# A change to a kernel

A Trainium2 kernel in raw Bass. Each change is traced through the code before it is run; then its result is given, and at the end why.

## The inputs

From the reference program:

~~~python
D_MODEL = 1024
BATCH = 1
SEQ = 256
DEPTH = 2
N_ATTN_HEADS = 8
HEAD_DIM = 64
ATTN_WIDTH = N_ATTN_HEADS * HEAD_DIM
CONV_WIDTH = D_MODEL - ATTN_WIDTH
CONV_GROUPS = 8
MIX_WIDTH = ATTN_WIDTH + CONV_WIDTH
CONV_KERNEL = 31
IDX_HEADS = 8
IDX_DIM = 64
TOPK_KEYS = 256
ROPE_THETA = 500000.0
ROPE_DIM = HEAD_DIM // 4
Q_BLOCK = 128
PEER_HEADS = 8
PEER_KEYS = 128
PEER_EXPERTS = PEER_KEYS * PEER_KEYS
PEER_QDIM = 256
PEER_TOPK = 16
PEER_BLOCK = 128
NORM_EPS = 1e-6
IN_SIZES = (ATTN_WIDTH, ATTN_WIDTH, ATTN_WIDTH, IDX_HEADS * IDX_DIM, IDX_DIM, IDX_HEADS, 2 * CONV_WIDTH)
IN_COLS = 3 * ATTN_WIDTH + IDX_HEADS * IDX_DIM + IDX_DIM + IDX_HEADS + 2 * CONV_WIDTH
kernel_name = "hymba_dsa_conformer_peer_trunk"
F32 = jnp.float32
_drawn_inputs = setup_inputs
def setup_inputs(seed: int = 0) -> dict:
    key = jax.random.key(seed)
    ks = jax.random.split(key, 24)
    n = jax.random.normal
    L, D = DEPTH, D_MODEL
    x = n(ks[0], (BATCH, SEQ, D), F32)
    c = n(ks[1], (BATCH, D), F32)
    positions = jnp.broadcast_to(jnp.arange(SEQ, dtype=jnp.int32)[None, :], (BATCH, SEQ))
    w_ada = n(ks[2], (L, D, 6 * D), F32) * (0.5 * D ** -0.5)
    b_ada = n(ks[3], (L, 6 * D), F32) * 0.02
    w_in = n(ks[4], (L, D, IN_COLS), F32) * D ** -0.5
    q_norm_g = 1.0 + 0.02 * n(ks[5], (L, HEAD_DIM), F32)
    k_norm_g = 1.0 + 0.02 * n(ks[6], (L, HEAD_DIM), F32)
    idx_k_ln_g = 1.0 + 0.02 * n(ks[7], (L, IDX_DIM), F32)
    idx_k_ln_b = 0.02 * n(ks[8], (L, IDX_DIM), F32)
    conv_dw = n(ks[9], (L, CONV_KERNEL, CONV_WIDTH), F32) * CONV_KERNEL ** -0.5
    conv_b = 0.02 * n(ks[10], (L, CONV_WIDTH), F32)
    conv_ln_g = 1.0 + 0.02 * n(ks[11], (L, CONV_WIDTH), F32)
    conv_ln_b = 0.02 * n(ks[12], (L, CONV_WIDTH), F32)
    out_g_attn = 1.0 + 0.02 * n(ks[13], (L, ATTN_WIDTH), F32)
    out_g_conv = 1.0 + 0.02 * n(ks[14], (L, CONV_WIDTH), F32)
    w_out = n(ks[15], (L, MIX_WIDTH, D), F32) * MIX_WIDTH ** -0.5
    peer_wq = n(ks[16], (L, D, PEER_HEADS * PEER_QDIM), F32) * D ** -0.5
    peer_sub_keys = n(ks[17], (L, PEER_HEADS, 2, PEER_KEYS, PEER_QDIM // 2), F32) * (PEER_QDIM // 2) ** -0.5
    peer_u = n(ks[18], (L, PEER_EXPERTS, D), F32) * D ** -0.5
    peer_v = n(ks[19], (L, PEER_EXPERTS, D), F32) * PEER_HEADS ** -0.5
    return {"x": x, "c": c, "positions": positions, "w_ada": w_ada, "b_ada": b_ada,
            "w_in": w_in, "q_norm_g": q_norm_g, "k_norm_g": k_norm_g,
            "idx_k_ln_g": idx_k_ln_g, "idx_k_ln_b": idx_k_ln_b, "conv_dw": conv_dw,
            "conv_b": conv_b, "conv_ln_g": conv_ln_g, "conv_ln_b": conv_ln_b,
            "out_g_attn": out_g_attn, "out_g_conv": out_g_conv, "w_out": w_out,
            "peer_wq": peer_wq, "peer_sub_keys": peer_sub_keys, "peer_u": peer_u,
            "peer_v": peer_v}
def setup_inputs(seed=0):
    import zlib
    import numpy as np
    out = dict(_drawn_inputs(seed))
    spreads = {}
    factors = {'q_norm_g': 6.37,
     'k_norm_g': 6.756,
     'idx_k_ln_g': 2.854,
     'idx_k_ln_b': 3.391,
     'conv_b': 3.435,
     'conv_ln_g': 4.477,
     'conv_ln_b': 4.922,
     'out_g_attn': 5.047,
     'out_g_conv': 4.95}
    for name, (base, spread) in spreads.items():
        noise = np.random.default_rng([zlib.crc32(name.encode()), seed]).standard_normal(out[name].shape)
        drawn = base * np.exp(spread * noise) if base else spread * noise
        out[name] = __import__('jax').numpy.asarray(drawn.astype(out[name].dtype))
    for name, factor in factors.items():
        out[name] = (out[name] * factor).astype(out[name].dtype)
    return out
~~~

## The kernel

This version passes the check below. Parts that the changes do not touch are left out, as marked.

~~~python
from contextlib import ExitStack
import numpy as np
import concourse.bass as bass
from concourse import mybir
F32 = mybir.dt.float32
I32 = mybir.dt.int32
U32 = mybir.dt.uint32
ALU = mybir.AluOpType
ACT = mybir.ActivationFunctionType
AX = mybir.AxisListType
P = 128
NORM_EPS = 1e-6
# ... lines 13 to 16 left out
RING = 4
WSLOTS = 4
SLOTS = 13
HB, YB = 4, 6
CONV_BANK, PV_BANK = 6, 7
PARTS = 4
class Chain:
# ... lines 24 to 26 left out
        self(ins, wait=False)
# ... lines 28 to 31 left out
    def __call__(self, ins, sem=None, wait=True):
# ... lines 33 to 36 left out
        if wait:
            self.eng.wait_ge(s, n)
CAND_ROWS = [(0, 0, 1, 16), (16, 1, 3, 8), (40, 4, 4, 4), (56, 8, 8, 1)]
NCAND = 64
# ... lines 41 to 59 stand in the diff
    steps, turn = [], None
# ... lines 61 to 68 left out
def plan():
    seq = []
    def block(*name):
        seq.append(("block", name))
    def job(*name):
        seq.append(("job", name))
    def ada(p, where):
        for kind, l, b in ada_steps(p, where):
            if kind == "ada":
                block("ada", l, b)
# ... lines 79 to 105 stand in the diff
                job("skT", p, n)
# ... lines 107 to 113 left out
        for q in range(2):
            job("mT", p, q)
# ... lines 116 to 121 stand in the diff
            job("h2T", p, q)
# ... lines 123 to 132 stand in the diff
    return seq
def trunk(nc, x, c, positions, w_ada, b_ada, w_in, q_norm_g, k_norm_g, idx_k_ln_g, idx_k_ln_b,
          conv_dw, conv_b, conv_ln_g, conv_ln_b, out_g_attn, out_g_conv, w_out, peer_wq,
          peer_sub_keys, peer_u, peer_v, out):
    _, T, D = x.shape
    L = w_ada.shape[0]
    DH = q_norm_g.shape[1]
    TAPS, CW = conv_dw.shape[1:]
    AW = out_g_attn.shape[1]
    NH = AW // DH
    NI = NH
    ROT = DH // 4
    HALF = ROT // 2
    KT = D // P
    CT = CW // P
# ... lines 148 to 163 left out
    use_at = {u: i for i, u in enumerate(uses)}
    first_halves = [u for u in uses if (u[0], 1) in use_at and u[1] == 0]
    half_count = {u: i + 1 for i, u in enumerate(first_halves)}
    with ExitStack() as ctx:
        def sb(name, shape, dt=F32):
            return ctx.enter_context(nc.sbuf_tensor(name, shape, dt))
        def sem(name):
            return ctx.enter_context(nc.semaphore(name))
        xs = sb("xs", [P, 2, D])
        rows = sb("rows", [P, SLOTS, D])
        wring = sb("wring", [P, WSLOTS, 4 * 512])
        g1 = sb("g1", [P, D])
        g2 = sb("g2", [P, D])
        ln_gb = sb("ln_gb", [P, 2, CW])
        hT = sb("hT", [P, KT, P])
        hb = sb("hb", [P, D])
        pj = sb("pj", [P, 26 * DH])
        vals = sb("vals", [P, 2, AW])
        kT = sb("kT", [P, 4, T])
        kiT = sb("kiT", [P, T])
        hc = sb("hc", [P, CT, TAPS - 1 + T])
        diag_eq = sb("diag_eq", [P, 2, 8, P])
        mixed_use = sb("mixed_use", [P, 8 * 512])
        bias = sb("bias", [P, T])
# ... lines 188 to 196 left out
        ident = sb("ident", [P, P])
# ... lines 198 to 200 left out
        ones = sb("ones", [1, P])
        gain_small = sb("gain_small", [P, 4, DH])
        rope = sb("rope", [P, 2, 2, HALF])
# ... lines 204 to 209 left out
        wis = sb("wis", [P, NI])
        rs = sb("rs", [P, 16])
        halfv = sb("halfv", [P, 16])
        newt = sb("newt", [P, 16])
        bn6 = sb("bn6", [P, 6])
        mv = sb("mv", [P, 2])
        m8 = sb("m8", [P, 8])
        negm = sb("negm", [P, 2, 4])
# ... lines 218 to 238 left out
        lg = part(0, 1024).rearrange("p (b n) -> p b n", b=2)
        ex = part(1024, 1024).rearrange("p (b n) -> p b n", b=2)
        pt = part(2048, 1024).rearrange("p (b n) -> p b n", b=2)
        qT = part(3072, 512).rearrange("p (j t) -> p j t", j=4)
        qiT = part(3584, 512).rearrange("p (j t) -> p j t", j=4)
        sc = part(0, 2048).rearrange("p (g n) -> p g n", g=16)
        qpT = part(2048, 2048).rearrange("p (g t) -> p g t", g=16)
        relu = lg
        score, work = ex[:, 0, 0:T], ex[:, 1, 0:T]
        rt = pt[:, 0, :].rearrange("p (b n) -> p b n", b=2)
        sig = pt[:, 1, :]
        pjh = pj[:, :].rearrange("p (h d) -> p h d", d=DH)
        diags = diag_eq
        eq = diag_eq[:, 0, 0:4, :].rearrange("p b n -> p (b n)")
        ps = ctx.enter_context(nc.psum_tensor("ps", [P, 8, 512], F32))
        full = [sem(f"bank{b}_full") for b in range(RING)]
        free = [sem(f"bank{b}_free") for b in range(RING)]
        w_landed = [sem(f"weights_landed{s}") for s in range(WSLOTS)]
        half_used = sem("half_used")
        x_landed = [sem(f"x_landed{t}") for t in range(2)]
        c_landed = sem("c_landed")
# ... lines 260 to 265 stand in the diff
        act_step = sem("act_step")
# ... lines 267 to 270 left out
        rope_ready = sem("rope_ready")
        rope_args = sem("rope_args")
        h_ready = sem("h_ready")
        hT_ready = sem("hT_ready")
        sig_ready = sem("sig_ready")
        glu_done = sem("glu_done")
        diag_ready = sem("diag_ready")
        diag_used = sem("diag_used")
        conv_full = sem("conv_full")
        conv_taken = sem("conv_taken")
        proj_ready = sem("proj_ready")
        idx_ready = sem("idx_ready")
        idxT_ready = sem("idxT_ready")
        relu_ready = sem("relu_ready")
        relu_used = sem("relu_used")
        qk_ready = sem("qk_ready")
        qkT_ready = sem("qkT_ready")
# ... lines 288 to 294 left out
        silu_in = sem("silu_in")
        silu_done = sem("silu_done")
# ... lines 297 to 305 left out
        sel_ready = sem("sel_ready")
# ... lines 307 to 316 left out
        def bank(name):
            n = job_at[name]
            return n % RING, n // RING + 1
        def wait_full(eng, name):
            b, n = bank(name)
            eng.wait_ge(full[b], n)
            return ps[:, b, :]
# ... lines 324 to 330 left out
        def wait_row(eng, n):
            eng.wait_ge(row_landed[n % SLOTS], 16 * (n // SLOTS + 1))
        def wait_slot_free(eng, n):
            if n >= SLOTS:
                p, i = divmod(n - SLOTS, 2 * P)
                if i < P:
# ... lines 337 to 342 stand in the diff
            eng.dma_start(cw_raw[0:TAPS, :], conv_dw[l]).then_inc(small_landed[l], 16)
            eng.dma_start(cw_raw[TAPS:TAPS + 1, :], conv_b[l:l + 1, :]).then_inc(small_landed[l], 16)
            eng.dma_start(g_raw[0:4, :], out_g_attn[l, :].rearrange("(k n) -> k n", k=4)).then_inc(small_landed[l], 16)
            eng.dma_start(g_raw[4:8, :], out_g_conv[l, :].rearrange("(k n) -> k n", k=4)).then_inc(small_landed[l], 16)
            eng.dma_start(ln_gb[:, 0, :], conv_ln_g[l, :].partition_broadcast(P)).then_inc(small_landed[l], 16)
            eng.dma_start(ln_gb[:, 1, :], conv_ln_b[l, :].partition_broadcast(P)).then_inc(small_landed[l], 16)
# ... lines 349 to 351 left out
        def _(sp):
# ... lines 353 to 365 left out
            done_small = False
            for i, (name, h) in enumerate(uses):
# ... lines 368 to 374 stand in the diff
                    small_loads(sp, 1)
                    done_small = True
# ... lines 377 to 398 left out
        def _(pool):
            seq_ = Chain(pool, pool_step)
            pool.dma_start(brow[:, :], b_ada.rearrange("l (b n) -> (l b) n", n=512)).then_inc(brow_landed, 16)
# ... lines 402 to 408 stand in the diff
            seq_(pool.affine_select(out=tri[:, :], in_=tri[:, :], compare_op=ALU.is_ge, fill=NEG,
# ... lines 410 to 413 left out
            for i, first in enumerate(cand_start):
                seq_(pool.memset(row_start[:, i:i + 1], float(first)))
# ... lines 416 to 422 stand in the diff
            for p in range(PARTS):
                for k in range(P):
                    if k % 32 == 0:
                        pool.wait_ge(sel_ready, 4 * p + k // 32 + 1)
# ... lines 427 to 440 left out
        def _(pe):
# ... lines 442 to 445 left out
            def half(name, h, k=4):
                if h == 0:
                    next_is("block", name)
                i = use_at[(name, h)]
                pe.wait_ge(w_landed[i % WSLOTS], 16 * (i // WSLOTS + 1))
                return wring[:, i % WSLOTS, :].rearrange("p (k n) -> p k n", k=k)
            def open_job(*name):
                next_is("job", name)
                b, n = bank(name)
                if n > 1:
                    pe.wait_ge(free[b], n - 1)
                return b, ps[:, b, :]
            def turn4(name, srcs):
                b, o = open_job(*name)
                for i, s in enumerate(srcs):
                    n = s.shape[0]
                    ins = pe.transpose(o[:, i * n:(i + 1) * n], s, ident[0:n, 0:n])
                ins.then_inc(full[b], 1)
# ... lines 464 to 502 left out
            def proj(name, lhs):
                w = half(name, 0)
                b, o = open_job(*name)
                for h in range(2):
                    if h:
                        w = half(name, 1)
                    for j in range(4):
                        ins = pe.matmul(o, lhs[:, 4 * h + j, :], w[:, j, :], start=h + j == 0, stop=4 * h + j == 7)
                    if h == 0:
                        ins.then_inc(half_used, 1)
                ins.then_inc(full[b], 1)
            def proj_turned(block, name, rhs):
                w = [half(block, 0), half(block, 1)]
                b, o = open_job(*name)
                for i in range(4):
                    for k in range(KT):
                        ins = pe.matmul(o[:, i * P:(i + 1) * P], w[k // 4][:, k % 4, i * P:(i + 1) * P], rhs[:, k, :],
                                        start=k == 0, stop=k == KT - 1)
                        if (i, k) == (3, 3):
                            ins.then_inc(half_used, 1)
                ins.then_inc(full[b], 1)
            def conv(p, pair):
# ... lines 525 to 530 stand in the diff
                for n in (2 * pair, 2 * pair + 1):
                    ct, i0, i1 = CONV_BATCH[n]
                    cols = slice(ct * P, (ct + 1) * P)
                    if i0 == 0:
                        pe.matmul(o[:, cols], ident[0:TAPS + 1, TAPS:TAPS + 1].to_broadcast([TAPS + 1, P]),
# ... lines 536 to 542 stand in the diff
                    pe.wait_ge(diag_used, 16 * (p + 1))
                    pe.sem_inc(conv_full, 1)
            v_done = [0]
            def v_to(p, upto):
# ... lines 547 to 557 left out
                                ins.then_inc(v_used, 1)
# ... lines 559 to 601 stand in the diff
                    for i, h in enumerate(heads):
                        r = (h % 2) * DH
                        ins = pe.matmul(o[:, i * nk:(i + 1) * nk], qT[r:r + DH, h // 2, :], kT[r:r + DH, h // 2, 0:nk],
                                        start=True, stop=True)
                    ins.then_inc(full[b], 1)
                def values(n):
                    _, heads, nk = HEAD_SETS[n]
# ... lines 609 to 614 left out
                    ins.then_inc(pv_full, 1)
# ... lines 616 to 642 stand in the diff
                for q in range(2):
                    turn4(("mT", p, q), [hb[:, (4 * q + i) * P:(4 * q + i + 1) * P] for i in range(4)])
# ... lines 645 to 650 stand in the diff
                pe.wait_ge(spread_ready, p + 1)
                if p:
                    pe.wait_ge(y_taken, p)
                if p + 1 < PARTS:
                    pe.wait_ge(conv_taken, p + 2)
                    pe.wait_ge(pv_taken, p + 2)
                v_done[0] = 0
            def second(p):
# ... lines 659 to 671 left out
                def subkeys(b_):
                    pe.wait_ge(qpT_ready, 4 * p + b_ + 1)
                    b, o = open_job("s", p, b_)
                    for i in range(4):
                        g = 4 * b_ + i
                        ins = pe.matmul(o[:, i * NK:(i + 1) * NK], qpT[:, g, :], skT[:, g, :], start=True, stop=True)
                    ins.then_inc(full[b], 1)
# ... lines 679 to 688 stand in the diff
                turn4(("eT", p), [expert[:, :]])
                v_to(p - 1, 32)
            stage_at = {}
            for where in STAGE_PLACES:
# ... lines 693 to 699 stand in the diff
            for p in range(PARTS):
# ... lines 701 to 709 left out
        def _(act):
            seq_ = Chain(act, act_step)
            n_stage = [0]
            def evac(name, dst, sem_done, src=None):
                o = wait_full(act, name)
                b, n = bank(name)
                act.copy(dst, o if src is None else src(o)).then_inc(free[b], 1)
                if sem_done is not None:
                    act.wait_ge(free[b], n)
                    act.sem_inc(sem_done, 1)
            def evac_scaled(name, q, sem_done, scale, shift=None):
                o = wait_full(act, name)
                b, n = bank(name)
                for i in range(4):
                    k = 4 * q + i
                    ins = act.activation(hT[:, k, :], o[:, i * P:(i + 1) * P], ACT.Identity,
                                         bias=0.0 if shift is None else shift[:, k:k + 1], scale=scale[:, k:k + 1])
# ... lines 727 to 733 stand in the diff
                    b, n = bank(name)
                    if kind == "adaT" and b_ in ROW_BLOCKS:
                        g, ready = (g1, g1_ready) if b_ < 6 else (g2, g2_ready)
                        act.copy(g[:, 512 * (b_ % 2):512 * (b_ % 2) + 512], o).then_inc(free[b], 1)
                        act.wait_ge(free[b], n)
                        act.sem_inc(ready, 1)
                    elif kind == "adaT":
                        act.copy(modcol[:, l, b_ // 2, 4 * (b_ % 2):4 * (b_ % 2) + 4], o[:, 0:P:32]).then_inc(free[b], 1)
                        act.wait_ge(free[b], n)
                    else:
                        act.copy(stages[:, n_stage[0] % 2, :], o[:, 0:P]).then_inc(free[b], 1)
# ... lines 745 to 817 stand in the diff
                    if n == ns[-1]:
                        ada(p, "S")
# ... lines 820 to 832 stand in the diff
                    evac_scaled(("h2T", p, q), q, h2T_ready, modcol[:, l, 4, :], modcol[:, l, 3, :])
                def scores(b_):
# ... lines 835 to 854 stand in the diff
                if p + 1 < PARTS:
# ... lines 856 to 861 left out
        def _(dve):
            seq_ = Chain(dve, dve_step)
            tt, ts, stt = dve.tensor_tensor, dve.tensor_scalar, dve.scalar_tensor_tensor
            def rsqrt(last, width):
                seq_(last)
                v, y, s = halfv[:, 0:width], rs[:, 0:width], newt[:, 0:width]
                seq_(ts(y.bitcast(I32), v.bitcast(I32), -0.5, SEED, ALU.mult, ALU.add))
                for _ in range(3):
                    if width == 1:
                        seq_(stt(s, y, v, y, ALU.mult, ALU.mult))
                    else:
                        seq_(tt(s, y, y, ALU.mult))
                        seq_(tt(s, s, v, ALU.mult))
                    seq_(stt(y, s, 1.5, y, ALU.subtract, ALU.mult))
            def give(ins, name):
                b, n = bank(name)
                ins.then_inc(free[b], 1)
                dve.wait_ge(free[b], n)
# ... lines 880 to 959 left out
            def first(p):
                l, t = divmod(p, 2)
                def more_dots(n):
                    dots_to(p - 1, dotted[0] + n)
# ... lines 964 to 966 left out
                else:
# ... lines 968 to 974 stand in the diff
                ki = pjh[:, 24, :]
# ... lines 976 to 981 left out
                if p == 0:
# ... lines 983 to 989 stand in the diff
                seq_(tt(sq, qk, qk, ALU.mult))
                seq_(dve.tensor_reduce(halfv[:, 0:16], sq, AX.X, ALU.add))
                rsqrt(ts(halfv[:, 0:16], halfv[:, 0:16], 0.5 / DH, 0.5 * NORM_EPS, ALU.mult, ALU.add), 16)
                seq_(tt(qk, qk, rs[:, 0:16].unsqueeze(2).to_broadcast([P, 16, DH]), ALU.mult))
# ... lines 994 to 1004 stand in the diff
                    name = ("S", l, n)
# ... lines 1006 to 1011 left out
# ... lines 1012 to 1043 stand in the diff
                seq_(tt(ha.rearrange("p (h d) -> p h d", d=DH), ps[:, PV_BANK, :].rearrange("p (h d) -> p h d", d=DH),
# ... lines 1045 to 1153 left out
            for p in range(PARTS):
# ... lines 1155 to 1159 left out
                coefficients(p)
# ... lines 1161 to 1167 stand in the diff
def kernel(**inputs):
# ... lines 1169 to 1180 left out
~~~

## The check

Each version is built for the chip and then run in the instruction-level simulator with its race detector on. The run must end, and the outputs must be finite and agree with the reference within bounds. A version can fail by a data race, a semaphore race, a deadlock, NaN or inf, wrong values, a read of memory that it has not written, or a refusal by the build. The simulator fills memory that was never written with NaN and refuses most reads of bytes that still belong to an earlier tile.

## Change 1, to the kernel above

~~~diff
--- before.py
+++ after.py
@@ -41,19 +41,19 @@
 CONV_BATCH = [(ct, i, min(i + 8, 31)) for ct in range(4) for i in range(0, 31, 8)]
 HEAD_SETS = [(0, (0, 2, 4, 6), 128), (0, (1, 3, 5, 7), 128),
              (1, (0, 2), 256), (1, (4, 6), 256), (1, (1, 3), 256), (1, (5, 7), 256)]
-FIRST_DOTS = (0, 10, 22, 34)
 CHUNKS = [(0, 1), (2, 3, 4, 5)]
 ROW_BLOCKS = (4, 5, 10, 11)
-CONV_BETWEEN = [((1, 2, 3), (4, 5), (6,), (7,)),
-                ((1,), (2,), (3,), (4,), (5,), (6,), (7,), ())]
+CONV_BETWEEN = [(1, 2, 3), (4, 5), (6,), (7,)]
+FIRST_DOTS = (0, 10, 22, 34)
 ADA = {
     (0, "pre"): [(0, 0), (0, 1), (0, 2), (0, 3)],
     (0, "S"): [(0, 4), (0, 5)],
     (0, "mix"): [(0, 6), (0, 7), (0, 8), (0, 9)],
-    (0, "qp1"): [(1, 0), (1, 1)],
-    (0, "qp2"): [(1, 2), (1, 3)],
-    (0, "tail"): [(1, 6), (1, 7), (1, 8), (1, 9), (0, 10), (0, 11)],
+    (0, "out"): [(1, 0), (1, 1)],
+    (0, "tail"): [(1, 2), (1, 3)],
+    (1, "S"): [(0, 10), (0, 11)],
     (2, "S"): [(1, 4), (1, 5)],
+    (2, "mix"): [(1, 6), (1, 7), (1, 8), (1, 9)],
     (3, "S"): [(1, 10), (1, 11)],
 }
 def ada_steps(p, where):
@@ -79,27 +79,39 @@
             job(kind, l, b)
     for p in range(PARTS):
         l, t = divmod(p, 2)
-        ada(p, "pre")
         if t == 0:
             job("wT", l)
+        ada(p, "pre")
         for q in range(2):
             job("hT", p, q)
-        for name in ("qi", "ki", "q", "k"):
-            block(name, p)
-            job(name, p)
-        job("iT", p)
-        job("kiT", p)
-        for n in CHUNKS[t]:
-            job("dot", l, n)
-        for name in ("cg", "ca"):
-            block(name, p)
-            job(name, p)
-        job("qT", p)
-        job("kT", p)
+        if p == 0:
+            for name in ("qi", "ki", "q", "k"):
+                block(name, p)
+                job(name, p)
+            job("iT", p)
+            job("kiT", p)
+            for n in CHUNKS[t]:
+                job("dot", l, n)
+            for name in ("cg", "ca"):
+                block(name, p)
+                job(name, p)
+            job("qT", p)
+            job("kT", p)
+        else:
+            for name in ("cg", "ca", "qi", "ki", "q", "k", "v"):
+                block(name, p)
+                job(name, p)
+            job("iT", p)
+            job("kiT", p)
+            for n in CHUNKS[t]:
+                job("dot", l, n)
+            job("qT", p)
+            job("kT", p)
         ns = CHUNKS[t]
         job("S", l, ns[0])
-        block("v", p)
-        job("v", p)
+        if p == 0:
+            block("v", p)
+            job("v", p)
         if t == 0:
             block("sk", p)
             for n in range(4):
@@ -116,6 +128,7 @@
         for b in range(2):
             block("out", p, b)
             job("out", p, b)
+        ada(p, "out")
         if p:
             job("coefT", p - 1)
         for q in range(2):
@@ -123,10 +136,12 @@
         for b in range(4):
             block("wq", p, b)
             job("qp", p, b)
-            if b:
+            if p == 0:
+                job("s", p, b)
+            elif b:
                 job("s", p, b - 1)
-                ada(p, f"qp{b}")
-        job("s", p, 3)
+        if p:
+            job("s", p, 3)
         ada(p, "tail")
         job("eT", p)
     job("coefT", PARTS - 1)
@@ -260,6 +275,7 @@
         pos_landed = sem("pos_landed")
         brow_landed = sem("brow_landed")
         small_landed = [sem(f"small_landed{l}") for l in range(2)]
+        ident_made = sem("ident_made")
         consts_made = sem("consts_made")
         pool_step = sem("pool_step")
         dve_step = sem("dve_step")
@@ -337,6 +353,10 @@
                     eng.wait_ge(u_used, p * P + i + 1)
                 else:
                     eng.wait_ge(v_used, p * P + i - P + 1)
+        def tap_diag(p, n, j):
+            if p == 0 and n < SLOTS:
+                return rows[:, n, j * P:(j + 1) * P]
+            return diags[:, n % 2, j, :]
         def small_loads(eng, l):
             for i, g in enumerate((q_norm_g, k_norm_g, idx_k_ln_g, idx_k_ln_b)):
                 eng.dma_start(gain_small[:, i, :], g[l, :].partition_broadcast(P)).then_inc(small_landed[l], 16)
@@ -368,7 +388,7 @@
                 if i == WSLOTS:
                     sp.dma_start(xs[:, 0, :], x[0, 0:P, :]).then_inc(x_landed[0], 16)
                 slot = i % WSLOTS
-                if name == ("qi", 2) and not done_small:
+                if name == ("cg", 2) and not done_small:
                     sp.wait_ge(qk_ready, 2)
                     sp.wait_ge(silu_in, 2)
                     sp.wait_ge(conv_full, 2)
@@ -402,7 +422,8 @@
             seq_(pool.memset(ident[:, :], 0.0))
             seq_(pool.affine_select(out=ident[:, :], in_=ident[:, :], compare_op=ALU.not_equal, fill=1.0,
                                     base=0, pattern=[[-1, P]], channel_multiplier=1))
-            seq_(pool.memset(ones[:, :], 1.0))
+            seq_(pool.memset(ones[:, :], 1.0), ident_made)
+            small_loads(pool, 0)
             seq_(pool.iota(iota[:, :], [[1, 16]], base=0, channel_multiplier=0,
                            allow_small_or_imprecise_dtypes=True))
             seq_(pool.memset(tri[:, :], 0.0))
@@ -416,7 +437,6 @@
             seq_(pool.memset(hc[:, :, 0:TAPS - 1], 0.0), consts_made)
             pool.dma_start(posi[:, :], positions[0, :].rearrange("(a p) -> p a", p=P),
                            allow_slow_non_contiguous=True).then_inc(pos_landed, 16)
-            small_loads(pool, 0)
             pool.dma_start(xs[:, 1, :], x[0, P:2 * P, :]).then_inc(x_landed[1], 16)
             u_rows = peer_u.rearrange("l n d -> (l n) d")
             v_rows = peer_v.rearrange("l n d -> (l n) d")
@@ -525,6 +545,7 @@
                 l, t = divmod(p, 2)
                 o = ps[:, CONV_BANK, :]
                 if pair == 0:
+                    pe.wait_ge(consts_made, 1)
                     pe.wait_ge(glu_done, p + 1)
                     if p >= 2:
                         pe.wait_ge(y_taken, p - 1)
@@ -536,7 +557,7 @@
                                   cw_raw[:, cols], start=True, stop=False)
                     pe.wait_ge(diag_ready, 16 * p + n + 1)
                     for i in range(i0, i1):
-                        ins = pe.matmul(o[:, cols], hc[:, ct, t * P + i:t * P + i + P], diags[:, n % 2, i - i0, :],
+                        ins = pe.matmul(o[:, cols], hc[:, ct, t * P + i:t * P + i + P], tap_diag(p, n, i - i0),
                                         start=False, stop=i == TAPS - 1)
                     ins.then_inc(diag_used, 1)
                 if pair == 7:
@@ -559,43 +580,69 @@
                 v_done[0] = upto
             def first(p):
                 l, t = divmod(p, 2)
-                ada(p, "pre")
                 if t == 0:
                     pe.wait_ge(small_landed[l], SMALL)
                     b, o = open_job("wT", l)
                     for j in range(CT):
                         pe.transpose(o[:, 32 * j:32 * j + 32], cw_raw[:, j * P:(j + 1) * P], ident[0:32, 0:32])
                     pe.transpose(o[:, P:P + 8], g_raw[:, :], ident[0:8, 0:8]).then_inc(full[b], 1)
+                ada(p, "pre")
                 pe.wait_ge(h_ready, p + 1)
                 for q in range(2):
                     turn4(("hT", p, q), [hb[:, (4 * q + i) * P:(4 * q + i + 1) * P] for i in range(4)])
                 pe.wait_ge(hT_ready, 2 * (p + 1))
-                proj(("qi", p), hT)
-                half(("ki", p), 0, 16)
-                w = wring[:, use_at[(("ki", p), 0)] % WSLOTS, 0:KT * (DH + NI)].rearrange("p (k n) -> p k n", k=KT)
-                b, o = open_job("ki", p)
-                for k in range(KT):
-                    ins = pe.matmul(o[:, 0:DH + NI], hT[:, k, :], w[:, k, :], start=k == 0, stop=k == KT - 1)
-                ins.then_inc(full[b], 1)
-                proj(("q", p), hT)
-                proj(("k", p), hT)
-                pe.wait_ge(idx_ready, p + 1)
-                turn4(("iT", p), [pj[:, (8 + i) * P:(9 + i) * P] for i in range(4)])
-                turn4(("kiT", p), [pj[:, 12 * P:13 * P]])
-                pe.wait_ge(idxT_ready, 2 * (p + 1))
-                for n in CHUNKS[t]:
-                    _, heads, nk = HEAD_SETS[n]
-                    b, o = open_job("dot", l, n)
-                    for i, h in enumerate(heads):
-                        r = (h % 2) * DH
-                        ins = pe.matmul(o[:, i * nk:(i + 1) * nk], qiT[r:r + DH, h // 2, :], kiT[r:r + DH, 0:nk],
-                                        start=True, stop=True)
+                def key_index():
+                    half(("ki", p), 0, 16)
+                    w = wring[:, use_at[(("ki", p), 0)] % WSLOTS, 0:KT * (DH + NI)].rearrange("p (k n) -> p k n", k=KT)
+                    b, o = open_job("ki", p)
+                    for k in range(KT):
+                        ins = pe.matmul(o[:, 0:DH + NI], hT[:, k, :], w[:, k, :], start=k == 0, stop=k == KT - 1)
                     ins.then_inc(full[b], 1)
-                proj_turned(("cg", p), ("cg", p), hT)
-                proj_turned(("ca", p), ("ca", p), hT)
-                pe.wait_ge(qk_ready, p + 1)
-                turn4(("qT", p), [pj[:, i * P:(i + 1) * P] for i in range(4)])
-                turn4(("kT", p), [pj[:, (4 + i) * P:(5 + i) * P] for i in range(4)])
+                def index_dots():
+                    for n in CHUNKS[t]:
+                        _, heads, nk = HEAD_SETS[n]
+                        b, o = open_job("dot", l, n)
+                        for i, h in enumerate(heads):
+                            r = (h % 2) * DH
+                            ins = pe.matmul(o[:, i * nk:(i + 1) * nk], qiT[r:r + DH, h // 2, :], kiT[r:r + DH, 0:nk],
+                                            start=True, stop=True)
+                        ins.then_inc(full[b], 1)
+                if p == 0:
+                    proj(("qi", p), hT)
+                    key_index()
+                    proj(("q", p), hT)
+                    proj(("k", p), hT)
+                    pe.wait_ge(idx_ready, p + 1)
+                    turn4(("iT", p), [pj[:, (8 + i) * P:(9 + i) * P] for i in range(4)])
+                    turn4(("kiT", p), [pj[:, 12 * P:13 * P]])
+                    pe.wait_ge(idxT_ready, 2 * (p + 1))
+                    index_dots()
+                    proj_turned(("cg", p), ("cg", p), hT)
+                    proj_turned(("ca", p), ("ca", p), hT)
+                    pe.wait_ge(qk_ready, p + 1)
+                    turn4(("qT", p), [pj[:, i * P:(i + 1) * P] for i in range(4)])
+                    turn4(("kT", p), [pj[:, (4 + i) * P:(5 + i) * P] for i in range(4)])
+                else:
+                    proj_turned(("cg", p), ("cg", p), hT)
+                    proj_turned(("ca", p), ("ca", p), hT)
+                    proj(("qi", p), hT)
+                    conv(p, 0)
+                    key_index()
+                    conv(p, 1)
+                    for i, name in enumerate(("q", "k", "v")):
+                        proj((name, p), hT)
+                        conv(p, 2 + i)
+                    pe.wait_ge(idx_ready, p + 1)
+                    turn4(("iT", p), [pj[:, (8 + i) * P:(9 + i) * P] for i in range(4)])
+                    turn4(("kiT", p), [pj[:, 12 * P:13 * P]])
+                    conv(p, 5)
+                    pe.wait_ge(idxT_ready, 2 * (p + 1))
+                    index_dots()
+                    conv(p, 6)
+                    pe.wait_ge(qk_ready, p + 1)
+                    turn4(("qT", p), [pj[:, i * P:(i + 1) * P] for i in range(4)])
+                    turn4(("kT", p), [pj[:, (4 + i) * P:(5 + i) * P] for i in range(4)])
+                    conv(p, 7)
                 def logits(n):
                     _, heads, nk = HEAD_SETS[n]
                     b, o = open_job("S", l, n)
@@ -616,27 +663,29 @@
                 ns = CHUNKS[t]
                 pe.wait_ge(qkT_ready, 2 * (p + 1))
                 logits(ns[0])
-                proj(("v", p), hT)
-                conv(p, 0)
+                if p == 0:
+                    proj(("v", p), hT)
+                    conv(p, 0)
                 if t == 0:
                     raw = half(("sk", p), 0, 16)
                     for n in range(4):
                         turn4(("skT", p, n), [raw[:, 4 * n + i, :] for i in range(4)])
                 pe.wait_ge(proj_ready, 5 * (p + 1))
-                taps = CONV_BETWEEN[t]
                 for i, n in enumerate(ns):
                     if n != ns[-1]:
                         logits(n + 1)
-                    for pair in taps[2 * i]:
-                        conv(p, pair)
+                    if p == 0:
+                        for pair in CONV_BETWEEN[2 * i]:
+                            conv(p, pair)
                     if i:
                         values(n - 1)
                     if i == len(ns) - 1:
                         ada(p, "S")
                     pe.wait_ge(exp_ready, 6 * l + n + 1)
                     turn4(("PT", l, n), [ex[:, n % 2, j * P:(j + 1) * P] for j in range(4)])
-                    for pair in taps[2 * i + 1]:
-                        conv(p, pair)
+                    if p == 0:
+                        for pair in CONV_BETWEEN[2 * i + 1]:
+                            conv(p, pair)
                 values(ns[-1])
                 ada(p, "mix")
                 pe.wait_ge(mixed_ready, p + 1)
@@ -645,6 +694,7 @@
                 pe.wait_ge(mixedT_ready, 2 * (p + 1))
                 for b in range(2):
                     proj(("out", p, b), hT)
+                ada(p, "out")
             def start_v(p):
                 pe.wait_ge(coef_ready, p + 1)
                 turn4(("coefT", p), [coef[:, :]])
@@ -679,10 +729,12 @@
                 for b_ in range(4):
                     proj_turned(("wq", p, b_), ("qp", p, b_), hT)
                     v_to(p - 1, 4 + 2 * b_)
-                    if b_:
+                    if p == 0:
+                        subkeys(b_)
+                    elif b_:
                         subkeys(b_ - 1)
-                        ada(p, f"qp{b_}")
-                subkeys(3)
+                if p:
+                    subkeys(3)
                 ada(p, "tail")
                 v_to(p - 1, 20)
                 pe.wait_ge(sel_ready, 4 * (p + 1))
@@ -693,7 +745,7 @@
                 for kind, l, b_ in ada_steps(*where):
                     if kind == "adaT":
                         stage_at[(l, b_)] = len(stage_at)
-            pe.wait_ge(consts_made, 1)
+            pe.wait_ge(ident_made, 1)
             pe.wait_ge(cact_made, 1)
             first(0)
             second(0)
@@ -727,7 +779,7 @@
                 ins.then_inc(free[b], 1)
                 act.wait_ge(free[b], n)
                 act.sem_inc(sem_done, 1)
-            def ada(p, where):
+            def ada(p, where, batch=None):
                 for kind, l, b_ in ada_steps(p, where):
                     name = (kind, l, b_)
                     o = wait_full(act, name)
@@ -745,73 +797,107 @@
                         act.wait_ge(free[b], n)
                         act.sem_inc(stage_ready, 1)
                         n_stage[0] += 1
+                    if batch is not None and batch < SLOTS:
+                        make_diags(p, batch)
+                        batch += 1
             def four(o):
                 return o.rearrange("p (k t) -> p k t", k=4)
-            def make_diags(p, pair):
-                for n in (2 * pair, 2 * pair + 1):
+            def make_diags(p, *batches):
+                for n in batches:
                     ct, i0, i1 = CONV_BATCH[n]
-                    if 16 * p + n >= 2:
+                    if p or n == 15:
                         act.wait_ge(diag_used, 16 * p + n - 1)
                     for i in range(i0, i1):
-                        ins = act.activation(diags[:, n % 2, i - i0, :], ident[:, :], ACT.Copy,
+                        ins = act.activation(tap_diag(p, n, i - i0), ident[:, :], ACT.Copy,
                                              scale=cwT[:, ct, i:i + 1])
                     ins.then_inc(diag_ready, 1)
             def first(p):
                 l, t = divmod(p, 2)
-                ada(p, "pre")
                 if t == 0:
                     o = wait_full(act, ("wT", l))
                     b, n = bank(("wT", l))
                     act.copy(cwT[:, :, :].rearrange("p j t -> p (j t)"), o[:, 0:CT * (TAPS + 1)])
                     act.copy(gcol[:, :], o[:, P:P + 8]).then_inc(free[b], 1)
                     act.wait_ge(free[b], n)
+                if p == 0:
+                    make_diags(p, 0, 1, 2, 3, 4)
+                    ada(p, "pre", 5)
+                    act.wait_ge(rope_args, 1)
+                    flat = rope[:, :, :, :].rearrange("p s a f -> p (s a f)")
+                    act.activation(flat, flat, ACT.Sin).then_inc(rope_ready, 1)
                 for q in range(2):
                     evac_scaled(("hT", p, q), q, hT_ready, modcol[:, l, 1, :], modcol[:, l, 0, :])
-                evac(("qi", p), pj[:, 2 * AW:3 * AW], proj_ready)
-                o = wait_full(act, ("ki", p))
-                seq_(act.mul(wis[:, :], o[:, DH:DH + NI], float(NI) ** -0.5), wait=False)
-                evac(("ki", p), pjh[:, 24, :], proj_ready, src=lambda o: o[:, 0:DH])
-                evac(("q", p), pj[:, 0:AW], proj_ready)
-                evac(("k", p), pj[:, AW:2 * AW], proj_ready)
-                evac(("iT", p), qiT, idxT_ready, src=four)
-                evac(("kiT", p), kiT[:, t * P:(t + 1) * P], idxT_ready, src=lambda o: o[:, 0:P])
-                if p:
-                    act.wait_ge(sel_ready, 4 * p)
-                make_diags(p, 0)
-                for n in CHUNKS[t]:
-                    name = ("dot", l, n)
-                    o = wait_full(act, name)
-                    b, k = bank(name)
-                    if n >= 2:
-                        act.wait_ge(relu_used, 6 * l + n - 1)
-                    act.activation(relu[:, n % 2, :], o, ACT.Relu, scale=float(DH) ** -0.5).then_inc(free[b], 1)
-                    act.wait_ge(free[b], k)
-                    act.sem_inc(relu_ready, 1)
-                act.activation(sig, wait_full(act, ("cg", p)), ACT.Sigmoid).then_inc(sig_ready, 1)
-                b, n = bank(("cg", p))
-                act.wait_ge(sig_ready, p + 1)
-                act.sem_inc(free[b], 1)
-                evac(("qT", p), qT, qkT_ready, src=four)
-                evac(("kT", p), kT[:, :, t * P:(t + 1) * P], qkT_ready, src=four)
-                evac(("v", p), vals[:, t, :], proj_ready)
+                def key_index():
+                    o = wait_full(act, ("ki", p))
+                    seq_(act.mul(wis[:, :], o[:, DH:DH + NI], float(NI) ** -0.5), wait=False)
+                    evac(("ki", p), pjh[:, 24, :], proj_ready, src=lambda o: o[:, 0:DH])
+                def rectify():
+                    for n in CHUNKS[t]:
+                        name = ("dot", l, n)
+                        o = wait_full(act, name)
+                        b, k = bank(name)
+                        if n >= 2:
+                            act.wait_ge(relu_used, 6 * l + n - 1)
+                        act.activation(relu[:, n % 2, :], o, ACT.Relu, scale=float(DH) ** -0.5).then_inc(free[b], 1)
+                        act.wait_ge(free[b], k)
+                        act.sem_inc(relu_ready, 1)
+                def sigmoid():
+                    act.activation(sig, wait_full(act, ("cg", p)), ACT.Sigmoid).then_inc(sig_ready, 1)
+                    b, n = bank(("cg", p))
+                    act.wait_ge(sig_ready, p + 1)
+                    act.sem_inc(free[b], 1)
+                if p == 0:
+                    evac(("qi", p), pj[:, 2 * AW:3 * AW], proj_ready)
+                    key_index()
+                    evac(("q", p), pj[:, 0:AW], proj_ready)
+                    evac(("k", p), pj[:, AW:2 * AW], proj_ready)
+                    evac(("iT", p), qiT, idxT_ready, src=four)
+                    evac(("kiT", p), kiT[:, t * P:(t + 1) * P], idxT_ready, src=lambda o: o[:, 0:P])
+                    rectify()
+                    sigmoid()
+                    evac(("qT", p), qT, qkT_ready, src=four)
+                    evac(("kT", p), kT[:, :, t * P:(t + 1) * P], qkT_ready, src=four)
+                    evac(("v", p), vals[:, t, :], proj_ready)
+                    make_diags(p, 13, 14, 15)
+                else:
+                    if p:
+                        act.wait_ge(sel_ready, 4 * p)
+                    make_diags(p, 0, 1)
+                    sigmoid()
+                    evac(("qi", p), pj[:, 2 * AW:3 * AW], proj_ready)
+                    make_diags(p, 2, 3)
+                    key_index()
+                    make_diags(p, 4, 5)
+                    evac(("q", p), pj[:, 0:AW], proj_ready)
+                    make_diags(p, 6, 7)
+                    evac(("k", p), pj[:, AW:2 * AW], proj_ready)
+                    make_diags(p, 8, 9)
+                    evac(("v", p), vals[:, t, :], proj_ready)
+                    make_diags(p, 10, 11)
+                    evac(("iT", p), qiT, idxT_ready, src=four)
+                    evac(("kiT", p), kiT[:, t * P:(t + 1) * P], idxT_ready, src=lambda o: o[:, 0:P])
+                    make_diags(p, 12, 13)
+                    rectify()
+                    make_diags(p, 14, 15)
+                    evac(("qT", p), qT, qkT_ready, src=four)
+                    evac(("kT", p), kT[:, :, t * P:(t + 1) * P], qkT_ready, src=four)
                 if t == 0:
-                    make_diags(p, 1)
                     for n in range(4):
                         evac(("skT", p, n), skT[:, 4 * n:4 * n + 4, :].rearrange("p g n -> p (g n)"), skT_ready)
-                    make_diags(p, 2)
-                    make_diags(p, 3)
-                else:
-                    make_diags(p, 1)
+                def silu():
+                    act.wait_ge(silu_in, p + 1)
+                    act.activation(hb[:, AW:D], hb[:, AW:D], ACT.Silu).then_inc(silu_done, 1)
+                if p:
+                    silu()
                 ns = CHUNKS[t]
-                taps = CONV_BETWEEN[t]
-                for i, n in enumerate(ns):
+                for n in ns:
                     _, heads, nk = HEAD_SETS[n]
                     act.wait_ge(logits_ready, 6 * l + n + 1)
                     if n >= 2:
                         wait_full(act, ("PT", l, n - 2))
-                    for j, h in enumerate(heads):
-                        ins = act.activation(ex[:, n % 2, j * nk:(j + 1) * nk], lg[:, n % 2, j * nk:(j + 1) * nk],
-                                             ACT.Exp, bias=negm[:, n % 2, j:j + 1], scale=float(DH) ** -0.5,
+                    for i, h in enumerate(heads):
+                        ins = act.activation(ex[:, n % 2, i * nk:(i + 1) * nk], lg[:, n % 2, i * nk:(i + 1) * nk],
+                                             ACT.Exp, bias=negm[:, n % 2, i:i + 1], scale=float(DH) ** -0.5,
                                              accum_out=rsum[:, h:h + 1])
                         seq_(ins, sem=exp_part, wait=h == heads[-1])
                     act.sem_inc(exp_ready, 1)
@@ -820,13 +906,12 @@
                     if n >= 2:
                         act.wait_ge(pv_full, 6 * l + n - 1)
                     evac(("PT", l, n), pt[:, n % 2, :], ptT_ready)
-                    for pair in taps[2 * i + 1] + (taps[2 * i + 2] if i + 1 < len(ns) else ()):
-                        make_diags(p, pair)
                 ada(p, "mix")
-                act.wait_ge(silu_in, p + 1)
-                act.activation(hb[:, AW:D], hb[:, AW:D], ACT.Silu).then_inc(silu_done, 1)
+                if p == 0:
+                    silu()
                 for q in range(2):
                     evac_scaled(("mT", p, q), q, mixedT_ready, gcol)
+                ada(p, "out")
             def second(p):
                 l, t = divmod(p, 2)
                 for q in range(2):
@@ -835,20 +920,19 @@
                     evac(("s", p, b_), sc[:, 4 * b_:4 * b_ + 4, :].rearrange("p g n -> p (g n)"), s_ready)
                 for b_ in range(4):
                     evac(("qp", p, b_), qpT[:, 4 * b_:4 * b_ + 4, :].rearrange("p g t -> p (g t)"), qpT_ready)
-                    if b_:
+                    if p == 0:
+                        scores(b_)
+                    elif b_:
                         scores(b_ - 1)
-                        ada(p, f"qp{b_}")
-                scores(3)
+                if p:
+                    scores(3)
                 ada(p, "tail")
                 act.wait_ge(gexp_in, p + 1)
                 g = gate[:, p % 2, :, :].rearrange("p h k -> p (h k)")
                 act.activation(g, g, ACT.Exp).then_inc(gexp_done, 1)
             act.wait_ge(c_landed, 16)
             act.activation(cact[:, :], ccol[:, :], ACT.Silu).then_inc(cact_made, 1)
-            act.wait_ge(rope_args, 1)
-            flat = rope[:, :, :, :].rearrange("p s a f -> p (s a f)")
-            act.activation(flat, flat, ACT.Sin).then_inc(rope_ready, 1)
-            act.wait_ge(consts_made, 1)
+            act.wait_ge(ident_made, 1)
             first(0)
             second(0)
             for p in range(PARTS):
@@ -968,7 +1052,17 @@
                     dve.wait_ge(x_landed[t], 16)
                 rsqrt(half_mean_square(xs[:, t, :], D, hb[:, :]), 1)
                 seq_(ts(hb[:, :], xs[:, t, :], rs[:, 0:1], None, ALU.mult), h_ready)
-                more_dots(10)
+                def glu():
+                    dve.wait_ge(sig_ready, p + 1)
+                    name = ("ca", p)
+                    o = wait_full(dve, name).rearrange("p (j t) -> p j t", j=CT)
+                    at = TAPS - 1 + t * P
+                    give(tt(hc[:, :, at:at + P], o, sig.rearrange("p (j t) -> p j t", j=CT), ALU.mult), name)
+                    dve.sem_inc(glu_done, 1)
+                if p:
+                    more_dots(16)
+                    glu()
+                    more_dots(14)
                 if t == 0:
                     dve.wait_ge(small_landed[l], SMALL)
                 dve.wait_ge(proj_ready, 5 * p + 2)
@@ -983,7 +1077,7 @@
                     dve.wait_ge(rope_ready, 1)
                 seq_(rotate(t, 16, NI + 1))
                 seq_(dve.tensor_copy(pjh[:, 25, :], pjh[:, 24, :]), idx_ready)
-                more_dots(10)
+                more_dots(20)
                 dve.wait_ge(proj_ready, 5 * p + 4)
                 sq = hb[:, :].rearrange("p (h d) -> p h d", d=DH)
                 qk = pjh[:, 0:16, :]
@@ -994,11 +1088,26 @@
                 v4 = pj[:, 0:2 * AW].rearrange("p (s h d) -> p s h d", s=2, d=DH)
                 seq_(tt(v4, v4, gain_small[:, 0:2, :].unsqueeze(2).to_broadcast([P, 2, NH, DH]), ALU.mult))
                 seq_(rotate(t, 0, 16), qk_ready)
-                more_dots(6)
+                more_dots(14)
                 index_scores(l, t)
                 more_dots(2)
                 select(t)
-                more_dots(6)
+                more_dots(8)
+                hv = hb[:, AW:D]
+                def conv_norm():
+                    dve.wait_ge(conv_full, p + 1)
+                    o = ps[:, CONV_BANK, :]
+                    seq_(dve.bn_stats(bn6[:, :], o))
+                    seq_(dve.bn_aggr(mv[:, :], bn6[:, :]))
+                    rsqrt(ts(halfv[:, 0:1], mv[:, 1:2], 0.5, 0.5 * NORM_EPS, ALU.mult, ALU.add), 1)
+                    seq_(ts(hv, o, mv[:, 0:1], rs[:, 0:1], ALU.subtract, ALU.mult), conv_taken)
+                    seq_(tt(hv, hv, ln_gb[:, 0, :], ALU.mult))
+                    seq_(tt(hv, hv, ln_gb[:, 1, :], ALU.add), silu_in)
+                if p:
+                    conv_norm()
+                    more_dots(3)
+                else:
+                    glu()
                 def logits(n):
                     _, heads, nk = HEAD_SETS[n]
                     nh = len(heads)
@@ -1012,32 +1121,17 @@
                     seq_(ts(negm[:, n % 2, 0:nh], gmx[:, n % 2, 0:nh], -float(DH) ** -0.5, None, ALU.mult),
                          logits_ready)
                 ns = CHUNKS[t]
-                dve.wait_ge(sig_ready, p + 1)
-                name = ("ca", p)
-                o = wait_full(dve, name).rearrange("p (j t) -> p j t", j=CT)
-                at = TAPS - 1 + t * P
-                give(tt(hc[:, :, at:at + P], o, sig.rearrange("p (j t) -> p j t", j=CT), ALU.mult), name)
-                dve.sem_inc(glu_done, 1)
                 logits(ns[0])
-                more_dots(4)
                 logits(ns[1])
-                for n in ns[2:]:
-                    more_dots(4)
-                    logits(n)
-                more_dots(10)
-                dve.wait_ge(conv_full, p + 1)
-                o = ps[:, CONV_BANK, :]
-                seq_(dve.bn_stats(bn6[:, :], o))
-                seq_(dve.bn_aggr(mv[:, :], bn6[:, :]))
-                rsqrt(ts(halfv[:, 0:1], mv[:, 1:2], 0.5, 0.5 * NORM_EPS, ALU.mult, ALU.add), 1)
-                hv = hb[:, AW:D]
-                seq_(ts(hv, o, mv[:, 0:1], rs[:, 0:1], ALU.subtract, ALU.mult), conv_taken)
-                seq_(tt(hv, hv, ln_gb[:, 0, :], ALU.mult))
-                seq_(tt(hv, hv, ln_gb[:, 1, :], ALU.add), silu_in)
-                more_dots(4)
+                if p == 0:
+                    conv_norm()
                 dve.wait_ge(silu_done, p + 1)
                 rsqrt(half_mean_square(hv, CW, gy[:, :]), 1)
                 seq_(ts(hv, hv, rs[:, 0:1], None, ALU.mult))
+                for n in ns[2:]:
+                    more_dots(3)
+                    logits(n)
+                more_dots(8)
                 dve.wait_ge(pv_full, 6 * l + (2 if t == 0 else 6))
                 seq_(dve.reciprocal(rinv[:, :], rsum[:, :]))
                 ha = hb[:, 0:AW]
@@ -1161,7 +1255,7 @@
                 if p + 1 < PARTS:
                     second(p + 1)
             take_y(PARTS - 1)
-STAGE_PLACES = [(p, where) for p in range(PARTS) for where in ("pre", "S", "mix", "qp1", "qp2", "qp3", "tail")]
+STAGE_PLACES = [(p, where) for p in range(PARTS) for where in ("pre", "S", "mix", "out", "tail")]
 _INS = ["x", "c", "positions", "w_ada", "b_ada", "w_in", "q_norm_g", "k_norm_g", "idx_k_ln_g",
         "idx_k_ln_b", "conv_dw", "conv_b", "conv_ln_g", "conv_ln_b", "out_g_attn", "out_g_conv",
         "w_out", "peer_wq", "peer_sub_keys", "peer_u", "peer_v"]
~~~

### Trace

1. Hunks in order.
 - Tables: `CONV_BETWEEN` is flat; `ADA` moves blocks to "out", (1,"S"), (2,"mix").
 - `plan`: wT precedes ada "pre"; p≥1 runs cg, ca, qi, ki, q, k, v first; "out" ada is added; p=0 takes s right after qp.
 - New semaphore `ident_made`; `tap_diag` puts part 0 batches 0..12 in `rows`.
 - SP: `small_loads(sp, 1)` is triggered at ("cg",2).
 - Pool: `ident_made` on the ones memset; `small_loads(pool, 0)` earlier.
 - PE: `consts_made` wait in conv pair 0; first and second reordered.
 - ACT: diagonals and evacuations reordered, Sin moved, silu earlier for p≥1.
 - DVE: `glu` and `conv_norm` earlier for p≥1, dot counts changed.
 - `STAGE_PLACES` gains "out", loses qp1..qp3.

2. ADA coverage. Layer 0: 0-3 pre, 4-5 S, 6-9 mix, 10-11 at (1,"S"). Layer 1: 0-1 and 2-3 in part 0, 4-5 at (2,"S"), 6-9 at (2,"mix"), 10-11 at (3,"S"). That is 24 blocks, each once, and every key is in `STAGE_PLACES`. Is a block later than its reader? Modcol groups 3 and 4 of layer 1 are blocks 6-9, made before `second(2)`; groups 0 and 1 of layer 1 come in part 0, before `first(2)`. g2 of layer 0 is made in `first(1)`. Its consumer `take_y` is not printed, but y of part 0 cannot be complete before `second(1)`, where `v_to(p - 1, 32)` stands. These are in time.

3. Job order. For p≥1 the plan gives cg, ca, qi, ki, q, k, v, iT, kiT, dots, qT, kT, S; PE opens them in that order, conv using no ring job. For p=0 v follows S in both. "out" ada follows the out jobs in both; s follows qp for p=0, lags for p≥1, and s 3 comes last. `next_is` finds the same sequence.

4. Part 0 diagonals. `make_diags(p, 0, 1, 2, 3, 4)`, then `ada(p, "pre", 5)` makes one batch per step. Four blocks with a matrix step and a turn each give 8 steps, so batches 5..12; then 13, 14, 15. `diag_ready` reaches 16 in order (the body of `ada_steps` is left out, but every modcol block needs both kinds). A batch has at most 8 taps × 128 = 1024 columns, the row width D. Slots: 13 in diags 1, 14 in diags 0, 15 in diags 1. Only 15 reuses one, and it waits `diag_used` ≥ 14, which includes batch 13.

5. Could a peer gather overwrite `rows` while PE reads a tap? The gather's first slots have no free wait when n < SLOTS. Pool first waits `sel_ready` ≥ 1. PE does `pe.wait_ge(diag_used, 16 * (p + 1))` then `conv_full`; DVE's `conv_norm` waits that in `first(0)`, and selection belongs to `second(0)`. So the reads finish first. The same chain protects `eq`, an alias of diags 0, from batch 14; for p≥1 ACT waits `sel_ready` ≥ 4p before batch 0.

6. Removed early `consts_made` wait. PE and ACT start on `ident_made`, attached to the memset after the chained ident select, so ident and ones are complete. Conv reads the zero pad of hc: PE waits `consts_made` before pair 0. The moved `small_loads(pool, 0)` writes raw buffers that nobody reads before `small_landed`. wT waits `SMALL`, and ACT waits for the cwT copies through `free[b]` before using them. A few constant lines in Pool are left out; what printed PE and ACT code reads early is only ident and ones.

7. Diagonal cycle for p≥1. ACT: batches 0,1, sigmoid, qi, 2,3, ki, 4,5, q, 6,7, k, 8,9, v, 10,11, iT, kiT, 12,13, rectify, 14,15, qT, kT. PE: cg, ca, qi, pair 0, ki, pair 1, q, 2, k, 3, v, 4, iT, kiT, 5, dots, 6, qT, kT, 7. First trip: batch 3 needs `diag_used` ≥ 16p+2, met by pair 0, which needs batches 0,1 and `glu_done`. Middle: batch 9 needs 16p+8, pair 3 after k. Last: batch 15 needs 16p+14, pair 6 after the dots, and pair 6 needs batches 12,13, made before rectify. No circle.

8. Does `glu` deadlock? DVE waits `sig_ready` and ca, both ahead of conv pair 0; its 16 dots use rows of part p−1, whose slots were freed in the previous second or by DVE's own earlier dots. Ring: q waits for cg's bank (ACT), k for ca's bank (DVE `give`), v for qi's. All come earlier.

9. sig is `pt[:, 1, :]`, inside qpT's bytes. Sigmoid is now early: does it overwrite qpT while subkeys reads? ACT passed `sel_ready` ≥ 4p and itself evacuated the last s bank of part p−1, so those matmuls ended. PT later writes pt slot 1 only after `logits_ready`, which follows glu on DVE.

10. hc and the conv bank. Part 2's glu overwrites columns part 1's conv read; DVE has passed `conv_full` ≥ 2. Bank 6 is shared with y: pair 0 waits `y_taken` ≥ p−1 for p≥2, and `start_v` waits `conv_taken` ≥ p+2. Could `y_taken` now be owed after glu? xs rows for layer 1 must be finished before the normalisation at the head of `first`, so take_y must stand ahead; its call line is left out.

11. Silu order. p≥1: DVE `conv_norm` gives `silu_in`, then both logits, then waits `silu_done`. ACT evacuates skT before silu; skT 3 needs S's bank, freed by `logits(ns[0])` without silu. Fine. p=0: ACT runs silu after exp and PT of sets 0 and 1, all independent of `silu_done`. In part 1 and part 3, sets 4 and 5's logits come after `silu_done`, already given.

12. hb: `conv_norm` writes the upper half after the qk squares were consumed and after hT transposes completed, as `proj_ready` shows. Dots run while hv is live; the old code also ran `more_dots(4)` between `silu_in` and `silu_done`, so dots avoid hb. `gy` scratch is used earlier, on the same chained engine.

13. Dots. In the printed lines, in odd parts: 16+14+20+14+2+8+3+3+3+8 = 91, in part 2: 85. With a start of 34, the last FIRST_DOTS entry, part 1 comes to 125, not above 128. How `dots_to` bounds itself is left out.

14. SP's layer-1 loads. ("cg",2) is now the first block of part 2. It waits `qk_ready`, `silu_in`, `conv_full` all ≥ 2, from `first(1)`, whose weights precede it. The last readers of gains, ln_gb and cw_raw are covered. wT of layer 1 waits `small_landed[1]`, issued without needing `first(2)`.

15. The forecast is a pass. The riskiest new access is the part 0 taps in `rows` against the first gathers; `conv_full`, then `pool.wait_ge(sel_ready, ...)` closes it. The residue of doubt is in hidden `dots_to`, `ada_steps` and Pool lines.

Verdict before the run: it passes the check (chance of passing: 80 in 100).

### Result

The version deadlocked.

~~~text
DeadlockException: Deadlock detected!
simulate(): machine quiescent with 51 timeline(s) still parked — deadlock:
  core 0 I-103: parked on SemWait { wait: SyncWait { sync_type: semaphore, id: 112, ant_name: Some("half_used"), wait_mode: sem_ge_imm, wait_value: Some(11), wait_reg: None }, receive_overhead_ns: 0 }
  core 0 I-11220: parked on SemWait { wait: SyncWait { sync_type: semaphore, id: 101, ant_name: Some("bank1_full"), wait_mode: sem_ge_imm, wait_value: Some(8), wait_reg: None }, receive_overhead_ns: 7 }
  core 0 I-451: parked on SemWait { wait: SyncWait { sync_type: semaphore, id: 164, ant_name: Some("sel_ready"), wait_mode: sem_ge_imm, wait_value: Some(1), wait_reg: None }, receive_overhead_ns: 8 }
  core 0 I-4952: parked on SemWait { wait: SyncWait { sync_type: semaphore, id: 105, ant_name: Some("bank1_free"), wait_mode: sem_ge_imm, wait_value: Some(7), wait_reg: None }, receive_overhead_ns: 29 }
[cut]
~~~

## Trying a fix

The message is cut; ACT's wait is not shown. Counting two steps per "pre" block, jobs 25 and 29 are likely ("skT", 0, 0) and S set 1. Then `bank1_free` ≥ 7 is PE in `logits(n + 1)`, needing skT 0 evacuated, and `bank1_full` ≥ 8 is DVE in `logits(ns[1])`. Pool's `sel_ready` and SP's `half_used` follow. ACT runs `make_diags(p, 13, 14, 15)` before evacuating skT. Batch 15 waits `diag_used` ≥ 14, which is pair 6, but only pair 0 precedes S set 1 on PE: a circle. That added call sets it off. Batch 15 must come after ACT has served everything PE needs up to pair 6, and before pair 7. Just before the skT loop ends is too early, since PT 0 still needs `exp_ready`; after PT 0's evacuation fits. For p≥1 pair 6 precedes its wait independently.

~~~diff
--- before.py
+++ after.py
@@ -859,5 +859,5 @@
                     evac(("kT", p), kT[:, :, t * P:(t + 1) * P], qkT_ready, src=four)
                     evac(("v", p), vals[:, t, :], proj_ready)
-                    make_diags(p, 13, 14, 15)
+                    make_diags(p, 13, 14)
                 else:
                     if p:
@@ -907,4 +907,6 @@
                         act.wait_ge(pv_full, 6 * l + n - 1)
                     evac(("PT", l, n), pt[:, n % 2, :], ptT_ready)
+                    if p == 0 and n == 0:
+                        make_diags(p, 15)
                 ada(p, "mix")
                 if p == 0:
~~~

ACT now evacuates skT 0 to 3 and PT 0 without waiting for pair 6. After turning PT 0, PE runs pairs 4, 5 and 6 from batches already made, so `diag_used` reaches 14 and batch 15 follows. Pair 7 comes only after PT 1, whose exponentials ACT reaches next. `diag_ready` still counts in order to 16, and no memory is added. A later fault hidden by the early stop, in `dots_to` or the early `glu`, remains the main risk. Chance of passing: 80 in 100.

The patched version passed the check.

The run confirms the fix in the simulator; the patched version was not run on a chip. Moving batch 15 cures the circle and keeps the early diagonals and the new order. On ACT, set 1's exponentials now queue behind the wait for pair 6. Both hunks ran together, so neither is proven alone. The job numbers 25 and 29 rest on left-out lines, as "likely" says.

## Why change 1 failed

The rule comes from the code: a queue's later evacuation cannot run past its earlier wait. Before the change ACT called `make_diags(p, 1)` ahead of the skT evacuations, and its waits needed only pair 0, which PE runs before turning skT. A chip would hang too (not run); the Trainium skill's page "Debugging Trainium Hangs" names unsatisfiable semaphore waits as a cause.

The trace in hindsight. Step 4 went wrong. It found that "Only 15 reuses one, and it waits `diag_used` ≥ 14, which includes batch 13" and closed on the buffer being safe. It assumed without checking that PE could get there. Its "`diag_ready` reaches 16 in order" was false for the same reason. Step 15 then forecast a pass, wrongly, and placed the remaining doubt in hidden lines, though the two orders that make this circle are printed. Step 7 ran the circle of diagonals and pairs for p≥1 only.

Running part 0 the same way would have shown it. `CONV_BETWEEN = [(1, 2, 3), (4, 5), (6,), (7,)]` puts pair 6 after skT, `logits(n + 1)` and the first PT on PE, and ACT's evacuations for skT and PT stood behind the new call. With `RING = 4`, a job opened four after skT 0 needs the same bank. Step 11 did follow skT and the ring, but only for p≥1; its part 0 sentence began at exp and PT.

The removed lines were a hint: they made batches 4 to 7 after the skT loop, so their waits did not hold it back.

To carry over. When a change moves a producer's buffer-reuse wait earlier on a queue that also serves the consumer, check that the consumer can reach the awaited use without any evacuation or semaphore increment queued behind that wait, and do so for each branch, the first part included.
